# A change to a kernel

A Trainium2 kernel in Tile. Each change is traced through the code before it is run; then its result is given, and at the end why.

## The inputs

From the reference program:

~~~python
D_MODEL = 1024
BATCH = 1
SEQ = 512
DEPTH = 1
DEC_BATCH = 8
DEC_SEQ = 4
PAST_LEN = 1024
PAGE_SIZE = 128
HEAD_DIM = 64
NSA_HEADS = 8
NSA_KV_HEADS = 2
NSA_GROUP = NSA_HEADS // NSA_KV_HEADS
CMP_LEN = 32
CMP_STRIDE = 16
CMP_RATIO = CMP_LEN // CMP_STRIDE
CMP_HIDDEN = 64
SLC_BLOCK = 64
SLC_RATIO = SLC_BLOCK // CMP_STRIDE
N_SELECT = 16
WINDOW = 512
Q_BLOCK = 128
N_KV_SLOTS = 6
GLA_HEADS = 4
GLA_DK = 64
GLA_DV = 128
GLA_LOWRANK = 16
GLA_NORMALIZER = 16.0
GLA_CHUNK = 32
N_BUCKETS = 32
MAX_DISTANCE = 128
D_FF = ((8 * D_MODEL + 767) // 768) * 256
D_PLE = 256
EPS = 1e-6
NEG_INF = -1e30
FORCED_SCORE = 1e9
NSA_Q_DIM = NSA_HEADS * HEAD_DIM
NSA_KV_DIM = N_KV_SLOTS * NSA_KV_HEADS * HEAD_DIM
NSA_GATE_DIM = 3 * NSA_HEADS
GLA_QK_DIM = GLA_HEADS * GLA_DK
GLA_V_DIM = GLA_HEADS * GLA_DV
MIX_WIDTH = NSA_Q_DIM + GLA_V_DIM
IN_SPLITS = (NSA_Q_DIM, NSA_KV_DIM, NSA_GATE_DIM, GLA_QK_DIM, GLA_QK_DIM, GLA_V_DIM, GLA_LOWRANK, GLA_V_DIM)
IN_DIM = sum(IN_SPLITS)
~~~

The reference program's inputs, by name, type and shape:

~~~text
x_prompt: float32 [1, 512, 1024]
x_sample: float32 [8, 4, 1024]
cache_nsa_kv: float32 [1, 80, 128, 4, 2, 64]
cache_win_kv: float32 [1, 8, 512, 2, 2, 64]
state_gla: float32 [1, 8, 4, 64, 128]
page_table: int32 [8, 8]
p_prompt: float32 [1, 1, 512, 256]
p_sample: float32 [1, 8, 4, 256]
norm_mix: float32 [1, 1024]
w_in: float32 [1, 1024, 2856]
cmp_pe: float32 [1, 2, 32, 64]
cmp_w1: float32 [1, 2, 2048, 64]
cmp_w2: float32 [1, 2, 64, 64]
w_gk: float32 [1, 16, 256]
b_gk: float32 [1, 256]
gla_norm: float32 [1, 128]
w_o: float32 [1, 1024, 1024]
norm_ffn: float32 [1, 1024]
w_gate: float32 [1, 1024, 2816]
w_up: float32 [1, 1024, 2816]
w_down: float32 [1, 2816, 1024]
w_ple: float32 [1, 256, 1024]
norm_ple: float32 [1, 1024]
w_ple_gate: float32 [1, 1024, 1024]
rel_bias: float32 [32, 8]
norm_final: float32 [1024]
~~~

## The kernel

This version passes the check below. Parts that the changes do not touch are left out, as marked.

~~~python
from contextlib import ExitStack, nullcontext
import numpy as np
import concourse.bass as bass
import concourse.tile as tile
from concourse import mybir
from concourse._compat import with_exitstack
F32 = mybir.dt.float32
F32R = mybir.dt.float32r
I32 = mybir.dt.int32
AF = mybir.ActivationFunctionType
ALU = mybir.AluOpType
AX = mybir.AxisListType
D = 1024
SEQ = 512
NB = 8
# ... lines 16 to 22 stand in the diff
EPS = 1e-6
BIG = 1e30
FM_GLA = ("qg0", "qg1", "kg0", "kg1", "gg0", "gg1", "gg2", "gg3", "gl")
FM_NSA = ("kc", "vc", "ks", "kw", "q0", "q1", "q2", "q3")
FM = FM_GLA + FM_NSA
@with_exitstack
def kernel_body(ctx: ExitStack, tc: tile.TileContext, i: dict, o: dict):
    nc = tc.nc
    PE, ACT, DVE, POOL, SP = nc.tensor, nc.scalar, nc.vector, nc.gpsimd, nc.sync
    PSUM = bass.MemoryType.PSUM
    def pool(name, bufs=1, space=None, stack=ctx, side=None):
        kw = {"reuse_waits": "tile"}
        if space is not None:
            kw["space"] = space
        if side is not None:
            kw["side"] = side
        return stack.enter_context(tc.tile_pool(name=name, bufs=bufs, **kw))
    cst = pool("cst")
    wp = pool("wp")
    drp = pool("drp", space=bass.MemoryType.DRAM)
    psp = pool("psp", bufs=2, space=PSUM)
    pe, sp = [None], [None]
    def mm(out, lhsT, rhs, start=True, stop=True):
        pe[0] = PE.matmul(out, lhsT, rhs, start=start, stop=stop)
    def proj_ps(name="pj"):
        return psp.tile([128, 512], F32, name=name, tag="pj")
    def load_x(t, hf):
        c0, c1 = HALF[hf]
        for k in range(0, KT, 4):
            SP.dma_start(t[:, k:k + 4, c0:c1], i["xT"][:, k:k + 4, c0:c1])
    def const(name, shape, dtype=F32, src=None):
        t = cst.tile(list(shape), dtype, name="c_" + name)
        SP.dma_start(t, i[name] if src is None else src)
# ... lines 56 to 60 left out
    gcols = cst.tile([128, 4, KT], F32, name="gcols")
# ... lines 62 to 65 left out
    def gather_page(dst, n, src):
        POOL.indirect_dma_start(out=dst, out_offset=None, in_=src.rearrange("a p c -> (a p) c"),
                                in_offset=bass.IndirectOffsetOnAxis(ap=pidx[:, n:n + 1], axis=0))
    def load_page(dst, n, src):
        def go():
            v = SP.value_load(pt[0:1, n:n + 1], min_val=0, max_val=src.shape[0] - 1)
            return SP.dma_start(dst, src[bass.ds(v, 1)].rearrange("a p c -> p (a c)"))
        if len(issued) < 4:
            issued.append(go())
# ... lines 75 to 81 stand in the diff
        count[1] += 1
        sp[0] = SP.dma_start(raw[:, :n], src)
        return raw
    def load_w(src, n, lo=None, dst=None, raw=None):
        raw = fetch(src, n) if raw is None else raw
        if dst is None:
            count[0] += 1
# ... lines 89 to 95 stand in the diff
            DVE.tensor_sub(wl[:, :n], raw[:, :n], wh[:, :n])
        return wh, wl
    def acc3(ps, n, w, wk, xh, xl, xk, hf, start, stop):
        c0, c1 = HALF[hf]
        wh, wl = w
        s = slice(wk * 128, (wk + 1) * 128)
        mm(ps[:, :n], wh[:, s], xh[:, xk, c0:c1], start=start, stop=False)
        mm(ps[:, :n], wh[:, s], xl[:, xk, c0:c1], start=False, stop=False)
        mm(ps[:, :n], wl[:, s], xh[:, xk, c0:c1], start=False, stop=stop)
    def proj(src, nk, xh, xl, hf, w):
        c0, c1 = HALF[hf]
        ps = proj_ps()
        for k in range(nk):
            acc3(ps, c1 - c0, w, k, xh, xl, k, hf, k == 0, k == nk - 1)
# ... lines 110 to 140 left out
    def norm_split(scr, h, bc, hf, g, xh, xl):
        c0, c1 = HALF[hf]
        n = c1 - c0
        r = scr.tile([128, 288], F32, name="nrs", bufs=2)
        ACT.copy(r[:, :n], bc[:, :n])
        for k in range(KT):
            t = scr.tile([128, 288], F32, name="xn", bufs=3)
            gk = gcols[:, g, k:k + 1]
            last = (POOL if k % 2 else DVE).tensor_tensor(t[:, :n], h[:, k, c0:c1], r[:, :n], op=ALU.mult)
            ACT.activation(xh[:, k, c0:c1], t[:, :n], AF.Copy, scale=gk)
            dve = DVE.scalar_tensor_tensor(xl[:, k, c0:c1], t[:, :n], gk, xh[:, k, c0:c1], op0=ALU.mult, op1=ALU.subtract)
# ... lines 152 to 155 left out
    op_ = pool("op", stack=nsa)
    qF = op_.tile([128, NB, 32], F32, name="qF")
    POOL.memset(qF, 0.0)
    KTl = op_.tile([128, NB, 72], F32, name="KTl")
    VT = op_.tile([72, NB, 128], F32, name="VT")
    VCH = op_.tile([32, 2, 2, 64], F32R, name="VCH")
    GT = op_.tile([128, 4, 24], F32, name="GT")
    gate = [op_.tile([128, 4], F32, name=f"gate{z}") for z in range(2)]
# ... lines 164 to 169 stand in the diff
    VHL = ak.tile([128, 4, 4, 2, 64], F32R, name="VHL")
    bia = ak.tile([128, 2496], F32, name="bia")
    band = bia[:, 0:2048].rearrange("p (h c) -> p h c", h=8)
    cb = bia[:, 2048:2496].rearrange("p (h c) -> p h c", h=8)
    rowv = ak.tile([128, 1], F32, name="rowv")
    psa = pool("psa", space=PSUM, stack=att_)
    def g1(name="g1"):
        return psa.tile([128, 512], F32, name=name, tag="sc", bufs=SC)
    xpool = ctx.enter_context(ExitStack())
    xp = pool("xp", stack=xpool, side="right")
    inp = ctx.enter_context(ExitStack())
    xh = xp.tile([128, KT, TT], F32R, name="xh")
    xl = xp.tile([128, KT, TT], F32R, name="xl")
    gx = pool("gx", stack=inp, side="right")
    xt = gx.tile([128, KT * TT], F32, name="x", tag="x")
    x = xt.rearrange("p (k t) -> p k t", k=KT)
    cpool = ctx.enter_context(ExitStack())
    cp = pool("cp", stack=cpool, side="right")
    first = ctx.enter_context(ExitStack())
    np_ = pool("np", stack=first)
    tp_ = pool("tp", stack=first)
# ... lines 191 to 194 left out
    ident = const("ident", (128, 128))
    r_vc = fetch(i["win_fm"][FM.index("vc")], 1024)
    for hf in range(2):
        c0, c1 = HALF[hf]
# ... lines 199 to 218 left out
    SP.dma_start(r31, i["rel"][31:32, :].to_broadcast([128, 8]))
# ... lines 220 to 222 left out
    DVE.tensor_scalar(rel, rel, relm[:, 0:1], relm[:, 1:2], op0=ALU.mult, op1=ALU.add)
# ... lines 224 to 230 left out
    for z in range(3):
        ps = g1("tps")
        mm(ps[0:8, 0:480], rel[0:32, :], ohp[:, 480 * z:480 * z + 480])
        DVE.tensor_copy(tab[:, 480 * z:480 * z + 480], ps[0:8, 0:480])
    tabd = drp.tile([8, 1440], F32, name="tabd")
    w1 = cp.tile([128, 2, 8, 128], F32, name="w1")
    SP.dma_start(w1, i["w1"])
    w2 = cp.tile([128, 64], F32, name="w2")
    SP.dma_start(w2, i["w2"])
    cpv = cp.tile([128, 2, 8, 66], F32, name="cpv")
    SP.dma_start(cpv[:, :, :, 64:66], i["pe"])
    hA = cp.tile([128, NB * 128 + 64], F32, name="hA")
    peb = cp.tile([128, 1], F32, name="peb")
    xc = gx.tile([128, KT * TT], F32, name="xc", tag="x")
    def page_block(b):
# ... lines 246 to 252 stand in the diff
        pg = pages[b]
        for s in range(2):
            ps = g1("cps")
            with tc.issue_after(pe[0].ins):
                for k in range(8):
                    c = s * 128 + k * 16
                    mm(ps[:, :128], w1[:, s, k, :], pg[:, :, c:c + 16], start=k == 0, stop=k == 7)
            tmp = cp.tile([64, 2, 64], F32, name="ctmp", bufs=2)
# ... lines 261 to 263 left out
            ACT.copy(tmp.rearrange("p g (j n) -> p g j n", n=8), pv[64:128])
            ACT.copy(dst.rearrange("p g (j n) -> p g j n", n=8), pv[0:64])
            DVE.tensor_add(dst[:, :, 0:63], dst[:, :, 0:63], tmp[:, :, 1:64])
        if b + 2 < NB:
            pages.append(page_block(b + 2))
    def gelu2(ct, y, h):
        DVE.tensor_scalar_add(h, h, peb[:, 0:1])
        ACT.activation(ct, h, AF.Square)
        DVE.tensor_scalar(ct, ct, 0.044715, 1.0, op0=ALU.mult, op1=ALU.add)
        DVE.tensor_mul(ct, ct, h)
        ACT.activation(ct, ct, AF.Tanh, scale=float(np.sqrt(2.0 / np.pi)))
        DVE.scalar_tensor_tensor(y, ct, 1.0, h, op0=ALU.add, op1=ALU.mult)
    def compress_prompt():
        h = hA[:, 1024:1088]
        for s in range(2):
            ps = g1("cps")
# ... lines 280 to 295 left out
        for g in range(2):
            src = kpp[64 * g:64 * g + 64, 0:32]
# ... lines 298 to 302 left out
        for g in range(2):
            src = vpp[32 * g:32 * g + 32, 0:64]
# ... lines 305 to 321 left out
    def fm_tile(name, evac, w=None, lo=None, then=None):
        w = w or load_w(i["win_fm"][FM.index(name)], 1024, lo)
        for hf in range(2):
            c0, c1 = HALF[hf]
            evac(proj(None, KT, xh, xl, hf, w), hf, c0, c1, c1 - c0)
            if then:
                then(hf)
    def tm_group(gi, evac, lo=None, then=None):
        w = [load_w(i["win_tm"][gi, kk], 1024, lo) for kk in range(2)]
        for t in range(5):
            c0 = 128 * t if t < 4 else TT - 128
            ps = proj_ps()
            for k in range(KT):
                wh, wl = w[k // 4]
                s = slice((k % 4) * 256, (k % 4) * 256 + 256)
                x0, x1 = xh[:, k, c0:c0 + 128], xl[:, k, c0:c0 + 128]
                mm(ps[:, :256], x0, wh[:, s], start=k == 0, stop=False)
                mm(ps[:, :256], x0, wl[:, s], start=False, stop=False)
                mm(ps[:, :256], x1, wh[:, s], start=False, stop=k == KT - 1)
            evac(ps, t)
            if then:
                then(t)
    def ev_c(s):
        raw = cp.tile([128, TT], F32, name="kraw", bufs=2)
# ... lines 346 to 355 left out
    def ev_k(br):
        raw = cp.tile([128, TT], F32, name="kraw", bufs=2)
        def f(ps, hf, c0, c1, n):
            ACT.copy(raw[:, c0:c1], ps[:, :n])
            a = 32 + 512 * br + 256 * hf
            for g in range(2):
                src = ps[64 * g:64 * g + 64, :256]
# ... lines 363 to 371 left out
    def ev_q(r):
        def f(ps, hf, c0, c1, n):
            for g in range(2):
                src = ps[64 * g:64 * g + 64, :256]
                hi = Q[g][64 * g:64 * g + 64, r, 256 * hf:256 * hf + 256]
                lo = Q[g][64 - 64 * g:128 - 64 * g, r, 256 * hf:256 * hf + 256]
# ... lines 378 to 384 left out
    def ev_v(ps, t):
        raw = cp.tile([128, 256], F32, name="vraw", bufs=2)
        if t < 4:
            ACT.copy(raw, ps[:, :256])
            ACT.dma_start(o["kv_tm"][128 * t:128 * t + 128], raw)
            pv = ps[:, :256].rearrange("p (a d) -> p a d", a=4)
            ACT.copy(VHL[:, t, :, 0, :], pv)
            DVE.tensor_sub(VHL[:, t, :, 1, :], pv, VHL[:, t, :, 0, :])
        else:
            ACT.copy(raw[0:32], ps[96:128, :256])
            ACT.dma_start(o["kv_tm"][SEQ:], raw[0:32])
            ACT.dma_start(vnew, raw[0:32])
# ... lines 397 to 399 left out
    def ev_gl(ps, hf, c0, c1, n):
        ACT.copy(glr[32:48, c0:c1], ps[32:48, :n])
        ACT.activation(glr[0:24, c0:c1], ps[0:24, :n], AF.Tanh, scale=0.5)
    def gates():
        sel = cp.tile([24, 12], F32, name="sel")
        SP.dma_start(sel, i["sel"])
        ps = g1("gps")
        for q in range(4):
            PE.transpose(ps[:, 24 * q:24 * q + 24], glr[0:24, 128 * q:128 * q + 128], ident[0:24, 0:24])
        DVE.tensor_scalar(GT.rearrange("p a b -> p (a b)"), ps[:, 0:96], 0.5, 0.5, op0=ALU.mult, op1=ALU.add)
        sgS = cp.tile([24, NS], F32, name="sgS")
        DVE.tensor_scalar(sgS, glr[0:24, SEQ:], 0.5, 0.5, op0=ALU.mult, op1=ALU.add)
        for bg in range(2):
            gs = cp.tile([24, 4, 8, 4], F32, name="gs", bufs=2)
            DVE.tensor_mul(gs, sgS[:, 16 * bg:16 * bg + 16].rearrange("p (b t) -> p b t", t=4)[:, :, None, :].to_broadcast([24, 4, 8, 4]),
                           sel[:, 0:8][:, None, :, None].to_broadcast([24, 4, 8, 4]))
# ... lines 416 to 421 stand in the diff
    block(0)
    fm_tile("ks", ev_k(0))
    flip = tp_.tile([128, 128], F32, name="flip")
    SP.dma_start(flip, i["flip"])
    SP.dma_start(rowv, i["rowv"])
    rv = tp_.tile([128, 2496], F32, name="rv")
# ... lines 428 to 432 left out
    for z in range(5):
        ps = g1("fps")
        c0, c1 = 512 * z, min(512 * z + 512, 2496)
        mm(ps[:, :c1 - c0], flip, rv[:, c0:c1])
        ACT.copy(bia[:, c0:c1], ps[:, :c1 - c0])
    relS = tp_.tile([128, 4, 32], F32, name="relS")
    DVE.tensor_mul(relS[:, 0, :].rearrange("p (h t) -> p h t", t=4), rel[:, :, None].to_broadcast([128, 8, 4]),
                   dlt[:, None, :].to_broadcast([128, 8, 4]))
    DVE.tensor_copy(relS[:, 1:4, :], relS[:, 0:1, :].to_broadcast([128, 3, 32]))
    biasT = tp_.tile([128, 712], F32, name="biasT")
    for a, b in ((0, 512), (512, 712)):
        ps = g1("bps")
        mm(ps[:, 0:b - a], relS.rearrange("p a b -> p (a b)"), ohs[:, a:b])
        ACT.copy(biasT[:, a:b], ps[:, 0:b - a])
    SP.dma_start(biasd, biasT)
    block(1)
    compress_prompt()
    first.close()
    aq = pool("aq", stack=att_)
# ... lines 452 to 463 stand in the diff
    gv = pool("gv", stack=inp, side="right")
    vg = gv.tile([128, 5, 512], F32, name="vg")
    gin = gx.tile([128, KT * TT], F32, name="gin", tag="x")
    qg = gin[:, 0:2 * TT].rearrange("p (a t) -> p a t", a=2)
    kg = gin[:, 2 * TT:4 * TT].rearrange("p (a t) -> p a t", a=2)
    om_n = gin[:, 4 * TT:].rearrange("p (a t) -> p a t", a=4)
    sq_ = pool("sq", stack=inp, side="right")
    pp_ = pool("pp", stack=att_, side="right")
    def ev_scaled(dst, idx, scale):
        def f(ps, hf, c0, c1, n):
            ACT.activation(dst[:, idx, c0:c1], ps[:, :n], AF.Copy, scale=scale)
        return f
    def ev_vg(gi):
        def f(ps, t):
            cs = slice((gi - 1) * 256, gi * 256)
            if t < 4:
                ACT.copy(vg[:, t, cs], ps[:, :256])
            else:
                ACT.copy(vg[0:32, 4, cs], ps[96:128, :256])
        return f
    def ttr(out, in0, in1, init, acc):
        DVE.tensor_tensor_reduce(out=out, in0=in0, in1=in1, scale=1.0, scalar=init, op0=ALU.add, op1=ALU.min, accum_out=acc)
    def unit(qb, g):
        n1 = 128 * (qb + 1)
        nn = min(256, n1)
        nf = n1 - nn
        mn = pp_.tile([128, 4, 8], F32, name="mnp", bufs=2)
        sm = pp_.tile([128, 4, 3, 2], F32, name="smp", bufs=2)
        sc = pp_.tile([128, 4, 3], F32, name="scp", bufs=2)
        POOL.memset(sm, 0.0)
        Ps = []
        def qk(ps, r, a, n):
# ... lines 496 to 506 stand in the diff
            Z = g1("sc")
            for r in range(4):
                qk(Z[:, 32 * r:32 * r + 32], r, 0, 32)
            for r in range(4):
                first(r, Z[:, 32 * r:32 * r + 32])
        for r in range(4):
            hd = 4 * g + r
            P, Pv = Ps[r]
            X = g1("sc")
            if qb == 0:
# ... lines 517 to 521 left out
                S2 = X[:, 32:160], X[:, 160:288]
            else:
                Y = g1("sc")
                if qb == 3:
                    qk(X, r, 32, 512)
                    S2 = X, Y
                else:
                    qk(X[:, :32 + n1], r, 0, 32 + n1)
                    first(r, X[:, 0:32])
                    S2 = X[:, 32:32 + n1], Y[:, :n1]
                qk(Y[:, :n1], r, 544, n1)
            m = mn[:, r, :]
# ... lines 534 to 546 stand in the diff
        DVE.tensor_mul(sc, sc, GT[:, qb, :].rearrange("p (b h r) -> p h r b", b=3, h=2)[:, g])
# ... lines 548 to 557 stand in the diff
            tp = psa.tile([128, 512], F32, name="pT", tag="pT", bufs=PT)
            w = 32 if kt is None else 128
# ... lines 560 to 566 stand in the diff
            DVE.tensor_sub(pl[0:w], tp[0:w], ph[0:w])
            if kt is None:
                vst = VCH[:, g, :, :].rearrange("p a d -> p (a d)")
            else:
# ... lines 571 to 576 stand in the diff
        DVE.tensor_add(om_n[gs_, :, 128 * qb:128 * qb + 128], O[0:64].rearrange("p (r c) -> p r c", r=4),
                       tmp[gs_].rearrange("p (r c) -> p r c", r=4))
    biasS = pp_.tile([128, 712], F32, name="biasS")
    SP.dma_start(biasS, biasd)
    Gm = pp_.tile([128, 128], F32, name="Gm")
    SP.dma_start(Gm, i["Gm"])
    kc = pp_.tile([128, 14], F32, name="kc")
    SP.dma_start(kc, i["kc"])
    SG = []
    def ss(name):
        return psa.tile([128, 512], F32, name=name, tag="ss", bufs=1)
    def s_head(bg):
        P = sq_.tile([128, 1608], F32, name="Ps", bufs=2)
        mn = sq_.tile([128, 8], F32, name="mns", bufs=2)
        sm = sq_.tile([128, 16], F32, name="sms", bufs=2)
        ps = ss("stail")
        for b4 in range(4):
            mm(ps[32 * b4:32 * b4 + 32, 0:72], qF[:, 4 * bg + b4, :], KTl[:, 4 * bg + b4, :])
        DVE.tensor_tensor_reduce(out=P[:, 1536:1600], in0=ps[:, 0:64], in1=biasS[:, 640:704], scale=1.0, scalar=3e38,
                                 op0=ALU.add, op1=ALU.min, accum_out=mn[:, 0:1])
        DVE.tensor_add(P[:, 1600:1608], ps[:, 64:72], biasS[:, 704:712])
        DVE.tensor_reduce(mn[:, 1:3], P[:, 1600:1608].rearrange("p (b t) -> p b t", b=2), axis=AX.X, op=ALU.min)
        pc = P[:, 1536:1600]
        ACT.activation(pc, pc, AF.Exp, bias=mn[:, 0:1], scale=-1.0, accum_out=sm[:, 0:1])
        DVE.reciprocal(sm[:, 1:2], sm[:, 0:1])
        DVE.tensor_scalar_mul(pc, pc, sm[:, 1:2])
        ps = ss("simp")
# ... lines 604 to 618 left out
    def s_chunk(bg, c):
        P, pc, pen, mn, sm = SG[bg]
        ps = ss("sS")
        for b4 in range(4):
            b = 4 * bg + b4
            kt = pp_.tile([128, 512], F32, name="kch", bufs=2)
# ... lines 625 to 638 left out
        elif c == 1:
            DVE.tensor_add(P[:, 896:1024], ps[:, 384:512], biasS[:, 0:128])
            DVE.tensor_tensor_reduce(out=P[:, 512:896].rearrange("p (k c) -> p k c", c=64),
                                     in0=ps[:, 0:384].rearrange("p (k c) -> p k c", c=64),
                                     in1=pen[:, 8:14, None].to_broadcast([128, 6, 64]), scale=1.0,
                                     scalar=mn[:, 3:4], op0=ALU.add, op1=ALU.min, accum_out=mn[:, 7:8])
            pv = P[:, 896:1024].rearrange("p (k c) -> p k c", c=64)
            DVE.tensor_tensor_reduce(out=pv, in0=pv, in1=pen[:, 14:16, None].to_broadcast([128, 2, 64]), scale=1.0,
                                     scalar=mn[:, 7:8], op0=ALU.add, op1=ALU.min, accum_out=mn[:, 4:5])
        else:
            DVE.tensor_tensor_reduce(out=P[:, 1024:1536], in0=ps, in1=biasS[:, 128:640], scale=1.0,
                                     scalar=mn[:, 2:3], op0=ALU.add, op1=ALU.min, accum_out=mn[:, 5:6])
    def s_weights(bg):
        P, pc, pen, mn, sm = SG[bg]
        pieces = ((0, 1024, 1), (1024, 1536, 2), (1600, 1604, 1), (1604, 1608, 2))
        for z, (a, b, br) in enumerate(pieces):
            ACT.activation(P[:, a:b], P[:, a:b], AF.Exp, bias=mn[:, 3 + br:4 + br], scale=-1.0, accum_out=sm[:, 2 + z:3 + z])
# ... lines 656 to 659 left out
        for a, b, br in pieces:
            DVE.tensor_scalar_mul(P[:, a:b], P[:, a:b], sm[:, 11 + br:12 + br])
    def s_scores():
        for bg in range(2):
            s_head(bg)
            for c in range(3):
                yield from s_chunk(bg, c)
            s_weights(bg)
    scores = s_scores()
    def tick(*_):
        next(scores, None)
# ... lines 671 to 696 stand in the diff
    gz = pool("gz", stack=inp, side="right")
    om_g = gz.tile([128, 4, TT], F32, name="om_g")
    sp_ = pool("sp", stack=inp, side="right")
    gp = pool("gp", stack=nsa)
    def ev_silu(idx):
        def f(ps, hf, c0, c1, n):
            t = gz.tile([128, 288], F32, name="sth", bufs=2)
            ACT.activation(t[:, :n], ps[:, :n], AF.Tanh, scale=0.5)
            DVE.scalar_tensor_tensor(om_g[:, idx, c0:c1], t[:, :n], 1.0, ps[:, :n], op0=ALU.add, op1=ALU.mult)
        return f
    def s_values():
        for bg in range(2):
            P = SG[bg][0]
            O = psg.tile([128, 512], F32, name="sO", tag="sO", bufs=1)
            for kg_ in range(4):
                n = min(4, 13 - 4 * kg_)
                tp = proj_ps("sT")
                pT = sp_.tile([128, 512], F32, name="pT", bufs=2)
                for j in range(n):
                    kt = 4 * kg_ + j
                    w = 128 if kt < 12 else 72
                    PE.transpose(tp[0:w, 128 * j:128 * j + 128], P[:, 128 * kt:128 * kt + w], ident)
                if n == 4:
                    (ACT.copy if kg_ % 2 else DVE.tensor_copy)(pT, tp)
                else:
                    DVE.tensor_copy(pT[0:72, 0:128], tp[0:72, 0:128])
                for j in range(n):
                    kt = 4 * kg_ + j
                    w = 128
                    if kt < 8:
                        vt = sp_.tile([128, 4, 128], F32, name="vch", bufs=4)
                        for b4 in range(4):
                            m = 8 * (4 * bg + b4) + kt
                            if b4:
                                load_page(vt[:, b4, :], m, i["pgv"])
                            else:
                                gather_page(vt[:, b4, :], m, i["pgv"])
                    elif kt < 12:
                        vt = sp_.tile([128, 4, 128], F32, name="vch", bufs=4)
                        SP.dma_start(vt, i["winv"][bg, kt - 8])
                    else:
                        vt, w = VT[:, 4 * bg:4 * bg + 4, :], 72
                    with tc.issue_after(pe[0].ins):
                        for b4 in range(4):
                            c = 128 * j + 32 * b4
                            mm(O[32 * b4:32 * b4 + 32, 0:128], pT[0:w, c:c + 32], vt[0:w, b4, :], start=kt == 0, stop=kt == 12)
                    yield
            Os = sp_.tile([128, 128], F32, name="Os", bufs=2)
            ACT.copy(Os, O[:, 0:128])
            tp = g1("sOT")
            PE.transpose(tp[:, 0:128], Os, ident)
            for g in range(2):
                DVE.tensor_copy(om_n[64 * g:64 * g + 64, :, SEQ + 16 * bg:SEQ + 16 * bg + 16].rearrange("p r (b t) -> p b r t", t=4),
                                tp[64 * g:64 * g + 64, 0:128].rearrange("p (b h r t) -> p b h r t", b=4, h=2, r=4)[:, :, g])
# ... lines 751 to 758 stand in the diff
    SP.dma_start(tri4, i["tri4"])
    bmask = gp.tile([128, 8], F32, name="bmask")
    SP.dma_start(bmask, i["bmask"])
    glan = gp.tile([128, 1], F32, name="glan")
    SP.dma_start(glan, i["glan"])
# ... lines 764 to 781 stand in the diff
    kds = gp.tile([128, 2, NS], F32, name="kds")
    Es = gp.tile([128, 2, NS], F32, name="Es")
    POOL.memset(qm, 0.0)
    for ip in range(2):
        cs = slice(ip * 128, ip * 128 + 128)
        sps = g1("sps")
        mm(sps[:, 0:32], ls[0:32, 4, cs], tri4[:, 0, :])
        mm(sps[:, 32:64], ls[0:32, 4, cs], tri4[:, 1, :])
        Ens = gp.tile([128, 2, NS], F32, name="Ens", bufs=1)
        ACT.activation(Es[:, ip, :], sps[:, 0:32], AF.Exp)
        ACT.activation(Ens[:, 0, :], sps[:, 0:32], AF.Exp, scale=-1.0)
        ACT.activation(Ens[:, 1, :], sps[:, 32:64], AF.Exp)
        DVE.tensor_mul(qs[:, ip, :], qg[:, ip, SEQ:], Es[:, ip, :])
        DVE.tensor_mul(ksm[:, ip, :], kg[:, ip, SEQ:], Ens[:, 0, :])
        DVE.tensor_mul(kds[:, ip, :], kg[:, ip, SEQ:], Ens[:, 1, :])
        POOL.tensor_copy(qm[:, ip, :].rearrange("p (b c) -> p b c", c=36)[:, :, 0:4],
                         qs[:, ip, :].rearrange("p (b t) -> p b t", t=4))
    atm = gp.tile([32, 4, 32], F32, name="atm")
    for hh in range(2):
        hp = slice(64 * hh, 64 * hh + 64)
        attps = g1("attps")
        for ip in range(2):
            mm(attps[0:32, ip * 32:ip * 32 + 32], ksm[hp, ip, :], qs[hp, ip, :])
        DVE.tensor_mul(atm[:, hh::2, :], attps[0:32, 0:64].rearrange("p (h c) -> p h c", h=2),
                       tri4[:, 2:3, :].to_broadcast([32, 2, 32]))
    kdTp = g1("kdTp")
    kdT = gp.tile([32, 4, 64], F32, name="kdT")
    for ip in range(2):
        PE.transpose(kdTp[0:32, ip * 128:ip * 128 + 128], kds[:, ip, :], ident)
    DVE.tensor_copy(kdT.rearrange("p a b -> p (a b)"), kdTp[0:32, 0:256])
    vs3 = gp.tile([96, 512], F32R, name="vs3")
    kd3 = gp.tile([96, 4, 128], F32R, name="kd3")
    POOL.memset(kd3.bitcast(F32), 0.0)
    v4 = vg[0:32, 4, :]
    ACT.copy(vs3[0:32], v4)
    ACT.copy(vs3[64:96], v4)
    DVE.tensor_sub(vs3[32:64], v4, vs3[0:32])
    for hd in range(4):
        cs = slice(64 * (hd % 2), 64 * (hd % 2) + 64)
        ACT.copy(kd3[0:32, hd, cs], kdT[:, hd, :])
        ACT.copy(kd3[32:64, hd, cs], kdT[:, hd, :])
        DVE.tensor_sub(kd3[64:96, hd, cs], kdT[:, hd, :], kd3[0:32, hd, cs])
    oi = gp.tile([128, 128], F32, name="oi")
    ois = gp.tile([128, 128], F32, name="ois")
    oiq = psg.tile([128, 512], F32, name="oiq", tag="go", bufs=1)
    for ip in range(2):
        s01 = gp.tile([128, 17, 128], F32, name="s01", tag="S", bufs=2)
        s0, s1 = s01[:, 0:NB], s01[:, NB:2 * NB]
        SP.dma_start(s0, i["s0"][:, ip])
        for hh in range(2):
            hd = 2 * ip + hh
            hp = slice(64 * hh, 64 * hh + 64)
            for b in range(NB):
                mm(oiq[32 * hd:32 * hd + 32, 0:128], qm[hp, ip, 32 * b:32 * b + 32], s0[hp, b, :], start=b == 0, stop=b == NB - 1)
        for z in range(2):
            U = psu.tile([128, 512], F32, name="U", tag="U", bufs=2)
# ... lines 838 to 844 stand in the diff
                DVE.scalar_tensor_tensor(s1[:, b, :], s0[:, b, :], Es[:, ip, 4 * b + 3:4 * b + 4],
                                         U[:, (b % 4) * 128:(b % 4) * 128 + 128], op0=ALU.mult, op1=ALU.add)
        SP.dma_start(o["st_s"][:, ip], s1)
        tick()
    oip = g1("oip")
    for hd in range(4):
        mm(oip[32 * hd:32 * hd + 32, 0:128], atm[:, hd, :], vg[0:32, 4, hd * 128:hd * 128 + 128])
    ACT.copy(ois, oiq[:, 0:128])
    DVE.tensor_add(oi, oip[:, 0:128], ois)
    sst = gp.tile([128, 4], F32, name="sst")
    ACT.activation(ois, oi, AF.Square, accum_out=sst[:, 0:1])
    DVE.tensor_scalar(sst[:, 1:2], sst[:, 0:1], 1.0 / 128, EPS, op0=ALU.mult, op1=ALU.add)
    POOL.tensor_tensor(sst[:, 2:3], sst[:, 1:2], mhalf[:, 0:1], op=ALU.pow)
    DVE.tensor_scalar_mul(oi, oi, sst[:, 2:3])
    oit = g1("oit")
# ... lines 860 to 865 stand in the diff
        cs = slice(ip * 128, ip * 128 + 128)
        bps, rps = g1("bps"), g1("rps")
        for t in range(4):
            mm(bps[:, t * 128:t * 128 + 128], ls[:, t, cs], tri[:, 0, :])
        E = gp.tile([128, SEQ], F32, name="E", bufs=2)
        En = gp.tile([128, SEQ], F32, name="En", bufs=2)
        X = gp.tile([128, SEQ], F32, name="X", bufs=2)
        ACT.activation(E, bps, AF.Exp)
        ACT.activation(En, bps, AF.Exp, scale=-1.0)
        for t in range(4):
            mm(rps[:, t * 128:t * 128 + 128], ls[:, t, cs], tri[:, 1, :])
        ACT.activation(X, rps, AF.Exp)
        DVE.tensor_mul(En, kg[:, ip, :SEQ], En)
        DVE.tensor_mul(X, kg[:, ip, :SEQ], X)
        qe = gp.tile([128, SEQ], F32, name="qe", bufs=2)
        DVE.tensor_mul(qe, qg[:, ip, :SEQ], E)
        kdp = g1("kdp")
        for t in range(4):
            PE.transpose(kdp[:, t * 128:t * 128 + 128], X[:, t * 128:t * 128 + 128], ident)
        S = gp.tile([128, 17, 128], F32, name="S", bufs=2)
        POOL.memset(S[:, 0, :], 0.0)
        kv = kdp.rearrange("p (t c) -> p t c", t=4)
        for c in range(4):
            cp_ = slice(32 * c, 32 * c + 32)
            (ACT.copy if c % 2 else DVE.tensor_copy)(kdz[cp_, :, c, :], kv[cp_])
        tick()
        for t in range(4):
            U = psu.tile([128, 512], F32, name="U", tag="U", bufs=2)
            for c in range(4):
                for hh in range(2):
                    hd = 2 * ip + hh
                    mm(U[64 * hh:64 * hh + 64, 128 * c:128 * c + 128], kdz[:, t, c, 64 * hh:64 * hh + 64],
                       vg[:, t, hd * 128:hd * 128 + 128])
# ... lines 899 to 908 stand in the diff
            attp = g1("att")
            for t in range(4):
                ts = slice(128 * t, 128 * t + 128)
                mm(attp[:, ts], En[hp, ts], qe[hp, ts])
            att = gp.tile([128, 4, 128], F32, name="atts", bufs=2)
            DVE.tensor_mul(att, attp.rearrange("p (t c) -> p t c", t=4),
                           tri[:, 2:3, :].to_broadcast([128, 4, 128]))
            atts.append(att)
        tick()
        for hh in range(2):
            hd = 2 * ip + hh
            hp = slice(64 * hh, 64 * hh + 64)
            SP.dma_start(o["st_p"][hd], S[hp, 16, :])
            op = psu.tile([128, 512], F32, name="U", tag="U", bufs=2) if hh else psg.tile([128, 512], F32, name="go", tag="go", bufs=1)
            for t in range(4):
                ts = slice(128 * t, 128 * t + 128)
                mm(op[:, ts], atts[hh][:, t, :], vg[:, t, hd * 128:hd * 128 + 128], start=True, stop=False)
                for c in range(4):
# ... lines 927 to 932 stand in the diff
            og = gp.tile([128, 4, 128], F32, name="og", bufs=2)
            so = gp.tile([128, 4, 128], F32, name="so", bufs=1)
            st = gp.tile([128, 12], F32, name="gst", bufs=2)
            ACT.activation(so, op.rearrange("p (t c) -> p t c", t=4), AF.Square)
            DVE.tensor_reduce(st[:, 0:4], so, axis=AX.X, op=ALU.add)
            DVE.tensor_scalar(st[:, 4:8], st[:, 0:4], 1.0 / 128, EPS, op0=ALU.mult, op1=ALU.add)
            POOL.tensor_tensor(st[:, 8:12], st[:, 4:8], mhalf, op=ALU.pow)
            DVE.tensor_mul(og, op.rearrange("p (t c) -> p t c", t=4),
                           st[:, 8:12][:, :, None].to_broadcast([128, 4, 128]))
            tick()
            ogp = g1("ogp")
            with tc.issue_after(pe[0].ins):
                for t in range(4):
                    PE.transpose(ogp[:, t * 128:t * 128 + 128], og[:, t, :], ident)
            DVE.scalar_tensor_tensor(om_g[:, hd, 0:SEQ], ogp, glah[:, 0:1], om_g[:, hd, 0:SEQ],
                                     op0=ALU.mult, op1=ALU.mult)
# ... lines 949 to 961 stand in the diff
    h = hp_.tile([128, KT, TT], F32, name="h")
    xh = hp_.tile([128, KT, TT], F32R, name="xh3", tag="xh")
    xl = hp_.tile([128, KT, TT], F32R, name="xl3", tag="xl")
    third.append(pool("wx"))
    count[0] = count[1] = 0
    fp = pool("fp")
    psf = pool("psf", space=PSUM)
# ... lines 969 to 975 stand in the diff
        c0, c1 = HALF[hf]
        n = c1 - c0
        DVE.tensor_add(h[:, mt, c0:c1], h[:, mt, c0:c1], ps[:, :n])
        sq_add(fp, acc[hf], h[:, mt, c0:c1], mt == 0)
    def new_acc():
        return [fp.tile([128, 288], F32, name="acc2", bufs=4) for _ in range(2)]
    def stats(hf):
        return rstd(fp, nm, [acc[hf]], hf)
    def norm(dg, hf, g):
        norm_split(fp, h, bcast(nm, dg, hf), hf, g, xh, xl)
    def resident(src, n, mt, tag):
        dst = [wr.tile([128, n], F32R, name=f"{tag}{z}{mt}") for z in "hl"]
        return load_w(src, n, POOL if mt % 2 else None, dst)
    acc = new_acc()
    w = w_wo
    own = {mt: [wr.tile([128, 1024], F32R, name=f"wo{z}{mt}") for z in "hl"] for mt in (7, 6, 5, 2, 3, 4)}
    load_x(h, 0)
    w += [load_w(i["wo"][mt], 1024, POOL if mt % 2 else None, own[mt]) for mt in range(2, KT)]
    load_x(h, 1)
    dg = [None, None]
# ... lines 996 to 1003 stand in the diff
                with tc.issue_after(pe[0].ins):
                    norm(dg[0], 0, 1)
        dg[hf] = stats(hf)
    res.close()
    xpool.close()
    hid = ctx.enter_context(ExitStack())
    hd_ = pool("hd", stack=hid, side="right")
    hh = hd_.tile([128, NFF, TT], F32R, name="hh")
    hl = hd_.tile([128, NFF, TT], F32R, name="hl")
    for mt in range(NFF):
        wg = load_w(i["wg"][mt], 1024)
        wu = load_w(i["wu"][mt], 1024)
        if 2 <= mt < 18:
            with tc.issue_after(sp[0].ins):
                if mt < 10:
                    SP.dma_start(o["wk"][mt - 2], i["wink"][mt - 2])
                else:
                    z = mt - 10
                    SP.dma_start(o["wv"][z // 4, z % 4], i["winv"][z // 4, z % 4])
        for hf in range(2):
            c0, c1 = HALF[hf]
            n = c1 - c0
            pg, pu = pk("pg"), pk("pu")
            for ps, w in ((pg, wg), (pu, wu)):
                for k in range(KT):
                    acc3(ps, n, w, k, xh, xl, k, hf, k == 0, k == KT - 1)
                if mt == 0 and hf == 0 and w is wg:
# ... lines 1031 to 1041 left out
    for mt in range(KT):
# ... lines 1043 to 1082 left out
    def finish(dg, hf):
        c0, c1 = HALF[hf]
# ... lines 1085 to 1088 left out
        for k in range(0, KT, 2):
            y = pl_.tile([128, 2, 288], F32, name="y", bufs=4)
            for j in range(2):
                src, gk = h[:, k + j, c0:c1], gcols[:, 3, k + j:k + j + 1]
# ... lines 1093 to 1098 left out
    for hf in (1, 0):
        c0, c1 = HALF[hf]
        n = c1 - c0
        for mt in range(KT):
            pg, pp = pk("pg"), pk("pp")
# ... lines 1104 to 1129 left out
def _bucket(n):
    n = np.maximum(n, 0)
    nf = np.maximum(n, 1).astype(np.float32)
# ... lines 1133 to 1141 left out
    same = j // 32 == i // 32
    c["tri"] = np.stack([(same & (j <= i)) / 16.0, (same & (j > i)) / 16.0, same & (j <= i)], 1).astype(f)
    j, i = j[:32], i[:, :32]
    same = j // 4 == i // 4
# ... lines 1146 to 1172 left out
def _layout(z):
# ... lines 1174 to 1185 left out
    gl = np.zeros((D, 128), f)
# ... lines 1187 to 1244 left out
~~~

## The check

Each version is built for the chip and then run in the instruction-level simulator with its race detector on. The run must end, and the outputs must be finite and agree with the reference within bounds. A version can fail by a data race, a semaphore race, a deadlock, NaN or inf, wrong values, a read of memory that it has not written, or a refusal by the build. The simulator fills memory that was never written with NaN and refuses most reads of bytes that still belong to an earlier tile. Tile gives a tile its slot at its first write; tiles of one tag take their slots in the order in which the code first writes them, while other ready work may be reordered; a deadlock over slots is found when the kernel is built.

## Change 1, to the kernel above

~~~diff
--- before.py
+++ after.py
@@ -16,7 +16,7 @@
 NT = 4
 NS = NB * NT
 TT = SEQ + NS
-WRAW, PT, SC = 2, 2, 2
+PT, SC, NP = 2, 2, 6
 HALF = ((0, 256), (256, TT))
 KT = D // 128
 NFF = 22
@@ -75,7 +75,7 @@
         else:
             with tc.issue_after(issued[-4].ins):
                 issued.append(go())
-    third, count = [], [0, 0]
+    third, count = [], [0, 0, 0]
     def fetch(src, n):
         own, b = (third[0], 1) if third and count[1] % 3 == 0 else (wp, 2)
         raw = own.tile([128, 1024], F32, name="wraw", bufs=b)
@@ -89,7 +89,10 @@
             own, b = (third[0], 1) if third and count[0] % 3 == 0 else (wp, 2)
             dst = [own.tile([128, 1024], F32R, name=name, bufs=b) for name in ("wh", "wl")]
         wh, wl = dst
-        ACT.copy(wh[:, :n], raw[:, :n])
+        if lo is POOL:
+            POOL.tensor_scalar(wh[:, :n], raw[:, :n], 1.0, 0.0, op0=ALU.mult, op1=ALU.add)
+        else:
+            ACT.copy(wh[:, :n], raw[:, :n])
         if lo is POOL:
             POOL.tensor_tensor(wl[:, :n], raw[:, :n], wh[:, :n], op=ALU.subtract)
         else:
@@ -164,6 +167,7 @@
     glr = op_.tile([64, TT], F32, name="glr")
     vnew = drp.tile([NS, 256], F32, name="vnew")
     biasd = drp.tile([128, 712], F32, name="biasd")
+    lsd = drp.tile([128, 5, 256], F32, name="lsd")
     att_ = ctx.enter_context(ExitStack())
     ak = pool("ak", stack=att_)
     KD = [[ak.tile([128, 1056], F32R, name=f"KD{z}{g}") for g in range(2)] for z in range(2)]
@@ -246,7 +250,10 @@
         pg = xc[:, 2048 * (b % 2):2048 * (b % 2) + 2048].rearrange("p (j c) -> p j c", j=8)
         with tc.issue_after(last.ins):
             for j in range(8):
-                gather_page(pg[:, j, :], b * 8 + j, i["pgc"])
+                if j % 2:
+                    load_page(pg[:, j, :], b * 8 + j, i["pgc"])
+                else:
+                    gather_page(pg[:, j, :], b * 8 + j, i["pgc"])
         return pg
     pages = [page_block(b) for b in range(2)]
     def block(b):
@@ -416,6 +423,23 @@
             ps = g1("gsp")
             mm(ps[:, 0:4], gs.rearrange("p b h t -> p (b h t)"), sel[:, 8:12])
             DVE.tensor_copy(gate[bg], ps[:, 0:4])
+    def decays():
+        wgk = cp.tile([64, 256], F32, name="wgk")
+        SP.dma_start(wgk[32:49, :], i["wgk"])
+        ls = cp.tile([128, 5, 256], F32, name="ls")
+        zm = cp.tile([128, 5, 256], F32, name="zm")
+        POOL.memset(ls[:, 4, :], 0.0)
+        POOL.memset(zm[:, 4, :], 0.0)
+        for t in range(5):
+            n = 128 if t < 4 else 32
+            ps = g1("zps")
+            mm(ps[:n, :256], glr[32:49, 128 * t:128 * t + n], wgk[32:49, :])
+            ACT.activation(ls[:n, t, :], ps[:n, :256], AF.Abs)
+            ACT.activation(ls[:n, t, :], ls[:n, t, :], AF.Exp, scale=-1.0)
+            DVE.tensor_scalar(zm[:n, t, :], ps[:n, :256], 0.0, None, op0=ALU.min)
+        ACT.activation(ls, ls, AF.Ln, bias=1.0)
+        DVE.tensor_sub(ls, zm, ls)
+        ACT.dma_start(lsd, ls)
     fm_tile("kc", ev_c(0), w_kc)
     fm_tile("vc", ev_c(1), load_w(None, 1024, raw=r_vc))
     SP.dma_start(tabd, tab)
@@ -452,12 +476,13 @@
     Q = [aq.tile([128, 4, SEQ], F32R, name=f"Q{g}") for g in range(2)]
     fm_tile("kw", ev_k(1))
     block(2)
+    fm_tile("gl", ev_gl)
+    decays()
     tm_group(0, ev_v, then=lambda t: block({1: 3, 3: 4}[t]) if t in (1, 3) else None)
     for r in range(3):
         fm_tile(f"q{r}", ev_q(r))
         block(5 + r)
     fm_tile("q3", ev_q(3))
-    fm_tile("gl", ev_gl)
     gates()
     compress_pages()
     cpool.close()
@@ -496,11 +521,9 @@
             for z in range(2):
                 mm(ps, Q[g][:, r, 128 * qb:128 * qb + 128], KD[z][g][:, a:a + n], start=z == 0, stop=z == 1)
         for r in range(4):
-            if qb > 1 or r % 2 == 0:
-                Pt = pp_.tile([128, 1088], F32, name="Pp", bufs=5)
-            off = 0 if qb > 1 else (32 + 2 * n1) * (r % 2)
-            P = Pt[:, off:off + 32 + 2 * n1]
-            Ps.append((P, P[:, 32:32 + 2 * n1].rearrange("p (b c) -> p b c", b=2)))
+            P = pp_.tile([128, 544], F32, name="Pp", bufs=NP)
+            P1 = P[:, 32 + n1:32 + 2 * n1] if qb < 2 else pp_.tile([128, 512], F32, name="Pq", bufs=5)[:, 0:n1]
+            Ps.append((P, (P[:, 32:32 + n1], P1)))
         def first(r, C):
             ttr(Ps[r][0][:, 0:32], C, cb[:, 4 * g + r, 24 - 8 * qb:56 - 8 * qb], 3e38, mn[:, r, 0:1])
         if qb == 3:
@@ -534,13 +557,13 @@
             for b in range(2):
                 if nf:
                     DVE.tensor_reduce(m[:, 3 + b:4 + b], S2[b][:, :nf], axis=AX.X, op=ALU.min)
-                ttr(Pv[:, b, nf:], S2[b][:, nf:], band[:, hd, 256 - nn:], m[:, 3 + b:4 + b] if nf else 3e38, m[:, 1 + b:2 + b])
+                ttr(Pv[b][:, nf:], S2[b][:, nf:], band[:, hd, 256 - nn:], m[:, 3 + b:4 + b] if nf else 3e38, m[:, 1 + b:2 + b])
             ACT.activation(P[:, 0:32], P[:, 0:32], AF.Exp, bias=m[:, 0:1], scale=-1.0, accum_out=sm[:, r, 0, 0:1])
             for b in range(2):
                 if nf:
-                    ACT.activation(Pv[:, b, :nf], S2[b][:, :nf], AF.Exp, bias=m[:, 1 + b:2 + b], scale=-1.0,
+                    ACT.activation(Pv[b][:, :nf], S2[b][:, :nf], AF.Exp, bias=m[:, 1 + b:2 + b], scale=-1.0,
                                    accum_out=sm[:, r, 1 + b, 0:1])
-                ACT.activation(Pv[:, b, nf:], Pv[:, b, nf:], AF.Exp, bias=m[:, 1 + b:2 + b], scale=-1.0,
+                ACT.activation(Pv[b][:, nf:], Pv[b][:, nf:], AF.Exp, bias=m[:, 1 + b:2 + b], scale=-1.0,
                                accum_out=sm[:, r, 1 + b, 1:2])
         DVE.tensor_reduce(sc, sm, axis=AX.X, op=ALU.add)
         DVE.reciprocal(sc, sc)
@@ -548,10 +571,12 @@
         if qb == 0:
             DVE.tensor_scalar_mul(sc[:, :, 0], sc[:, :, 0], rowv[:, 0:1])
         for r in range(4):
-            P, Pv = Ps[r]
+            P = Ps[r][0]
             DVE.tensor_scalar_mul(P[:, 0:32], P[:, 0:32], sc[:, r, 0:1])
-            DVE.tensor_scalar_mul(Pv[:, 0], Pv[:, 0], sc[:, r, 1:2])
-            POOL.tensor_scalar(Pv[:, 1], Pv[:, 1], sc[:, r, 2:3], 1.0, op0=ALU.mult, op1=ALU.mult)
+        for r in range(4):
+            Pv = Ps[r][1]
+            DVE.tensor_scalar_mul(Pv[0], Pv[0], sc[:, r, 1:2])
+            POOL.tensor_scalar(Pv[1], Pv[1], sc[:, r, 2:3], 1.0, op0=ALU.mult, op1=ALU.mult)
         O = psa.tile([128, 512], F32, name="pO", tag="pO", bufs=1)
         blocks = [(None, None)] + [(kt, b) for b in range(2) for kt in range(qb + 1)]
         for z, (kt, b) in enumerate(blocks):
@@ -560,7 +585,7 @@
             for r in range(4):
                 P, Pv = Ps[r]
                 PE.transpose(tp[0:w, 128 * r:128 * r + 128],
-                             P[:, 0:32] if kt is None else Pv[:, b, 128 * kt:128 * kt + 128], ident)
+                             P[:, 0:32] if kt is None else Pv[b][:, 128 * kt:128 * kt + 128], ident)
             ph = pp_.tile([128, 512], F32R, name="ph", bufs=3)
             pl = pp_.tile([128, 512], F32R, name="pl", bufs=3)
             ACT.copy(ph[0:w], tp[0:w])
@@ -571,6 +596,8 @@
                 vst = VHL[:, kt, 2 * b + g, :, :].rearrange("p a d -> p (a d)")
             mm(O, vst, ph[0:w], start=z == 0, stop=False)
             mm(O, vst, pl[0:w], start=False, stop=z == len(blocks) - 1)
+            if z % 4 == 2:
+                tick()
         tmp = pp_.tile([128, 512], F32, name="pOt", bufs=1)
         gs_ = slice(64 * g, 64 * g + 64)
         ACT.copy(tmp[gs_], O[64:128])
@@ -671,26 +698,24 @@
     tick()
     unit(3, 0)
     fm_tile("kg0", ev_scaled(kg, 0, 1.0), lo=POOL, then=tick)
+    unit(3, 1)
     unit(0, 0)
-    unit(3, 1)
+    unit(0, 1)
     fm_tile("kg1", ev_scaled(kg, 1, 1.0), lo=POOL, then=tick)
-    unit(0, 1)
     unit(2, 0)
     fm_tile("qg0", ev_scaled(qg, 0, 0.125), lo=POOL, then=tick)
+    tm_group(1, ev_vg(1), lo=POOL, then=tick)
+    tick()
+    unit(1, 0)
     fm_tile("qg1", ev_scaled(qg, 1, 0.125), lo=POOL, then=tick)
-    unit(1, 0)
-    tm_group(1, ev_vg(1), lo=POOL, then=tick)
     unit(2, 1)
     unit(1, 1)
     tm_group(2, ev_vg(2), lo=POOL, then=tick)
     tick()
-    tick()
-    tick()
-    tick()
     for _ in scores:
         pass
     att_.close()
-    psu = pool("psu", space=PSUM, stack=inp)
+    psu = pool("psu", space=PSUM)
     psg = pool("psg", space=PSUM, stack=inp)
     def g1(name="g1"):
         return psg.tile([128, 512], F32, name=name, tag="g1", bufs=2)
@@ -751,8 +776,6 @@
     values = s_values()
     def tick(*_):
         next(values, None)
-    wgk = gp.tile([64, 256], F32, name="wgk")
-    SP.dma_start(wgk[32:49, :], i["wgk"])
     tri = gp.tile([128, 3, 128], F32, name="tri")
     SP.dma_start(tri, i["tri"])
     tri4 = gp.tile([32, 3, 32], F32, name="tri4")
@@ -764,18 +787,7 @@
     glah = gp.tile([128, 1], F32, name="glah")
     DVE.tensor_scalar_mul(glah, glan, 0.5)
     ls = gp.tile([128, 5, 256], F32, name="ls")
-    POOL.memset(ls[:, 4, :], 0.0)
-    zm = gp.tile([128, 5, 256], F32, name="zm", tag="S", bufs=2)
-    for t in range(5):
-        n = 128 if t < 4 else 32
-        ps = g1("zps")
-        mm(ps[:n, :256], glr[32:49, 128 * t:128 * t + n], wgk[32:49, :])
-        ACT.activation(ls[:n, t, :], ps[:n, :256], AF.Abs)
-        ACT.activation(ls[:n, t, :], ls[:n, t, :], AF.Exp, scale=-1.0)
-        DVE.tensor_scalar(zm[:n, t, :], ps[:n, :256], 0.0, None, op0=ALU.min)
-    ACT.activation(ls, ls, AF.Ln, bias=1.0)
-    for a, b, n in ((0, 4, 128), (4, 5, 32)):
-        DVE.tensor_sub(ls[:n, a:b, :], zm[:n, a:b, :], ls[:n, a:b, :])
+    SP.dma_start(ls, lsd)
     qs = gp.tile([128, 2, NS], F32, name="qs")
     qm = gp.tile([128, 2, 36 * NB], F32, name="qm")
     ksm = gp.tile([128, 2, NS], F32, name="ksm")
@@ -838,7 +850,7 @@
             for hh in range(2):
                 hd = 2 * ip + hh
                 vb = gp.tile([96, 4, 128], F32R, name="vb", tag="atts", bufs=2)
-                POOL.tensor_tensor(vb, vs3[:, hd * 128:hd * 128 + 128][:, None, :].to_broadcast([96, 4, 128]),
+                DVE.tensor_tensor(vb, vs3[:, hd * 128:hd * 128 + 128][:, None, :].to_broadcast([96, 4, 128]),
                                    bmask[0:96, 4 * z:4 * z + 4][:, :, None].to_broadcast([96, 4, 128]), op=ALU.mult)
                 mm(U, kd3[:, hd, :], vb.rearrange("p b d -> p (b d)"), start=hh == 0, stop=hh == 1)
             for b in range(4 * z, 4 * z + 4):
@@ -860,6 +872,11 @@
     PE.transpose(oit[:, 0:128], oi, ident)
     og_s = gp.tile([128, 128], F32, name="og_s")
     ACT.activation(og_s, oit[:, 0:128], AF.Copy, scale=glah[:, 0:1])
+    def split_o(k, hf):
+        c0, c1 = HALF[hf]
+        src = om_n[:, k, c0:c1] if k < 4 else om_g[:, k - 4, c0:c1]
+        ACT.copy(xh2[:, k, c0:c1], src)
+        DVE.tensor_sub(xl2[:, k, c0:c1], src, xh2[:, k, c0:c1])
     kdz = gp.tile([128, 4, 4, 128], F32, name="kdz")
     POOL.memset(kdz, 0.0)
     for ip in range(2):
@@ -899,10 +916,15 @@
             for c in range(4 * t, 4 * t + 4):
                 DVE.scalar_tensor_tensor(S[:, c + 1, :], S[:, c, :], E[:, 32 * c + 31:32 * c + 32],
                                          U[:, (c % 4) * 128:(c % 4) * 128 + 128], op0=ALU.mult, op1=ALU.add)
+            tick()
         for j in range(2):
             fm_tile(f"gg{2 * ip + j}", ev_silu(2 * ip + j), lo=POOL, then=tick)
         if ip:
+            xh2 = xp.tile([128, KT, TT], F32R, name="xh2", tag="xh")
+            xl2 = xp.tile([128, KT, TT], F32R, name="xl2", tag="xl")
             w_wo = [load_w(i["wo"][mt], 1024) for mt in range(2)]
+            for k in range(6):
+                split_o(k, 0)
         atts, ops = [], []
         for hh in range(2):
             hp = slice(64 * hh, 64 * hh + 64)
@@ -927,6 +949,10 @@
                     mm(op[32 * c:32 * c + 32, ts], qe[hp, 128 * t + 32 * c:128 * t + 32 * c + 32],
                        S[hp, 4 * t + c, :], start=False, stop=True)
             ops.append(op)
+        if ip:
+            part = psu.tile([128, 512], F32, name="pk", tag="U", bufs=2)
+            for k in range(6):
+                acc3(part, HALF[0][1], w_wo[0], k, xh2, xl2, k, 0, k == 0, False)
         for hh in range(2):
             hd = 2 * ip + hh
             op = ops[hh]
@@ -949,13 +975,10 @@
     for _ in values:
         pass
     DVE.tensor_mul(om_g[:, :, SEQ:], om_g[:, :, SEQ:], og_s.rearrange("p (h t) -> p h t", h=4))
-    xh2 = xp.tile([128, KT, TT], F32R, name="xh2", tag="xh")
-    xl2 = xp.tile([128, KT, TT], F32R, name="xl2", tag="xl")
-    for c0, c1 in HALF:
-        for k in range(KT):
-            src = om_n[:, k, c0:c1] if k < 4 else om_g[:, k - 4, c0:c1]
-            ACT.copy(xh2[:, k, c0:c1], src)
-            DVE.tensor_sub(xl2[:, k, c0:c1], src, xh2[:, k, c0:c1])
+    for k in (6, 7):
+        split_o(k, 0)
+    for k in range(KT):
+        split_o(k, 1)
     nsa.close()
     inp.close()
     hp_ = pool("hp")
@@ -969,7 +992,9 @@
     res = ctx.enter_context(ExitStack())
     wr = pool("wr", stack=res, side="right")
     def pk(name="pk"):
-        return psf.tile([128, 512], F32, name=name, tag="pk", bufs=4)
+        count[2] += 1
+        own, tag = (psu, "U") if count[2] % 2 else (psf, "pk")
+        return own.tile([128, 512], F32, name=name, tag=tag, bufs=2)
     def nm(name):
         return psf.tile([128, 512], F32, name=name, tag="nm", bufs=2)
     def residual(mt, hf, ps, acc):
@@ -996,8 +1021,8 @@
     for hf in range(2):
         for mt in range(KT):
             c0, c1 = HALF[hf]
-            ps = pk()
-            for k in range(KT):
+            ps, done = (part, 6) if mt + hf == 0 else (pk(), 0)
+            for k in range(done, KT):
                 acc3(ps, c1 - c0, w[mt], k, xh2, xl2, k, hf, k == 0, k == KT - 1)
             residual(mt, hf, ps, acc)
             if hf and mt == 0:
~~~

### Trace

1. The diff, in order.
- Constants: `WRAW` goes, `NP = 6` is new. `count` gets a third entry.
- `load_w`: `wh` on POOL when `lo is POOL`.
- `lsd`: new DRAM tile.
- `page_block`: odd `j` use `load_page` on SP.
- `decays()`: new, with `wgk`, `ls`, `zm` in `cp`, PSUM tag `sc`; `fm_tile("gl")` moves before it.
- `unit`: `Pp` is now [128,544] x 6, new tag `Pq` [128,512] x 5, split scaling loop, a tick at `z % 4 == 2`.
- Unit order changes; `psu` moves to `ctx`.
- Late decay block becomes `SP.dma_start(ls, lsd)`; `vb` moves to DVE.
- `split_o`, early `xh2`/`xl2`, early `part` in tag `U`, a tick per `t`.
- `pk` alternates `psu` and `psf`, 2 buffers each.

2. `POOL.tensor_scalar(wh..., raw..., 1.0, 0.0, mult, add)`. Both operands are in SBUF and begin at partition 0, so the rule that GpSimd cannot touch PSUM is not met. POOL already wrote the F32R `wl` on this path. The next POOL instruction reads `wh`, from the same partitions, under Tile's dependency. With `lo` None the else branches run as before. Closed.

3. Does `load_page` fetch the same bytes as the gather? For b=0, j=1, n=1 the destination is `pg[:, 1, :]`, 128 x 256, and the source is one page viewed as `p (a c)` with a=1. The gather views the same array as `(a p) c`. `s_values` uses the two calls interchangeably with one index `m`, so index conventions agree. Last trip: b=7, j=7, n=63. `issue_after(last.ins)` binds only instructions on `last`'s engine, so SP is not held by it. Tile still makes the first write of `xc` wait for the release of `x` in tag `x`. For b=2 the half of `xc` is reused; block(0)'s matmuls read it earlier in the trace, so that hazard is tracked. The SP queue waits only on earlier work, and `issued[-4]` is always an earlier DMA. The setup of `pt` and `issued` is not printed.

4. `decays`: does every byte of `ls` and `zm` have a writer before `ACT.activation(ls, ls, AF.Ln, bias=1.0)` and the subtraction? Trips t=0..3 write 128 rows. For t=4, n=32 writes rows 0..31 and the two memsets of `[:, 4, :]` cover the rest, where Ln(1)=0 and 0-0=0. So `lsd` is finite and full. `glr[32:49]`: `ev_gl` writes rows 32..47 for both halves, columns 0..543. Row 48 has its writer in a line left out. Between the old place of `gl` and the old reader all shown code lacks such a write; the remaining omitted candidates stand mostly before the new call. `wgk[32:49]` starts at the same partition. `g1` still means the `psa` version, tag `sc`. The later `ls` load reads `lsd` after its only writer through a tracked DRAM tile. Closing `cp` is covered by the release of the DMA source.

5. `unit` shapes. qb=0: n1=128, P uses 32+256=288 columns. qb=1: n1=256, `P[:, 288:544]` ends at 544 exactly. qb=2: P uses 416 and `Pq` 384. qb=3: 544 and 512. Four `Pp` and at most four `Pq` live in a unit, against 6 and 5. For qb=3 the first writes are r=0..3 through `first`, then `Pq` in r order. The next unit's third `Pp` waits for an earlier unit's transposes, all earlier in program order. No circle of slots.

6. Space for `pp`: before 5 x 4352 = 21760 bytes, after 6 x 2176 + 5 x 2048 = 23296, up 1536. Left side at that point: wp 24576, op 11072, ak 35104, aq 16384, together 87136. Right side printed: xp 34816, gx 17408, gv 10240, sq about 13000, pp about 45300, together about 120800. That makes about 207900 of about 212992 bytes, with `cst` and scratch in left-out lines not included. The margin is narrow and the total cannot be formed. The `cp` growth of 11264 bytes falls before `pp` opens.

7. Ticks inside `unit`: blocks for qb=0 number 3, so z=2 ticks once; qb=3 has 9, ticking at z=2 and z=6. `tick` is defined before `unit(3, 0)`. The tick's matmuls go to tag `ss`, while `O` accumulates in `pO`. PSUM banks: pj 2, sc 2, pT 2, pO 1, ss 1, total 8. The Trainium skill says `first_mm` clears only its own bank, so `O` keeps its bits. Exhaustion is harmless through `next(scores, None)`, and the closing loop drains. Reordered units write disjoint columns of `om_n`.

8. PSUM after `att_.close()`: pj 2, U 2, g1 2, sO 1, go 1, total 8. After `inp.close()` `psg` is gone: pj 2, U 2, pk 2, nm 2, total 8. `psu` was opened below `psg`, so the closing order holds.

9. `vb` on DVE: `vs3` and `bmask[0:96]` both start at partition 0, same quadrant, so the skill's hang clause for two SBUF inputs is not met. Output F32R, as other DVE writes.

10. Early `xh2`: is `xh` still needed? Its slot passes at `split_o(0, 0)` when ip=1, after both `gg2` and `gg3`, the last readers; `gl` now runs far earlier. k=0..3 read `om_n[:, k, 0:256]`, finished by the units; `s_values` writes columns from 512 on. k=4,5 read `om_g` 0 and 1, finished when ip=0 ended. k=6,7 and all of half 1 are split after ip=1, the drained `values` and the `og_s` multiply. Every part of `xh2` is written before its read.

11. `part`: slots of U at ip=1 run t0:0, t1:1, t2:0, t3:1, op(hh=1):0, part:1. So `part` waits for the DVE reads of U at t=3, earlier in the trace. k=0..5 start the group; later `done` is 6 and k=6,7 add with start False, stop at k=7. No other tile takes that bank until `residual` reads it. `w_wo[0]` stays in `wp`, and the loads between carry `dst`. Accumulation survives.

12. `pk`: first call has count 1 and takes U slot 0, freed by op; the second takes psf. Pairs `pg, pu` split one to each tag, two buffers each, four in all as before. Users in left-out lines get alternating tags.

13. The added tick per `t` runs `s_values` earlier; `sT` is copied to `pT` before its yields, and `values` is drained before the final splits.

14. No fault follows from the printed lines. The riskiest access is the split accumulation in `part` across pool closes, closed by `psu` being on `ctx` and `range(done, KT)`. What remains open is the SBUF margin of step 6. The version is expected to pass.

Verdict before the run: it passes the check (chance of passing: 78 in 100).

### Result

The version passed the check.

## Why change 1 passed

A near version deadlocked:

~~~text
DeadlockException: Deadlock detected!
Tile wraw_6082 (needed by I-6083, InstDMACopy from kernel.py::83) is waiting for a slot of tag 'wraw' (without tag= or offset=, a tile's tag is its name) of pool 'wp' (bufs=2); all of that tag's slots are held by wraw_6070, wraw_6074.
Tile sT_5982 (needed by I-5984, InstMatmult from kernel.py::743) is waiting for a slot of tag 'pj' of pool 'psp' (bufs=2); all of that tag's slots are held by pk_5916, pk_5917.
If the tiles on a line above must be live at the same time, raise bufs= for their tag or give some of them another tag.
  line 1265, in kernel: with tile.TileContext(nc) as tc:
~~~

From that version to this one:

~~~diff
--- before.py
+++ after.py
@@ -76,5 +76,5 @@
             with tc.issue_after(issued[-4].ins):
                 issued.append(go())
-    third, count = [], [0, 0]
+    third, count = [], [0, 0, 0]
     def fetch(src, n):
         own, b = (third[0], 1) if third and count[1] % 3 == 0 else (wp, 2)
@@ -716,5 +716,5 @@
         pass
     att_.close()
-    psu = pool("psu", space=PSUM, stack=inp)
+    psu = pool("psu", space=PSUM)
     psg = pool("psg", space=PSUM, stack=inp)
     def g1(name="g1"):
@@ -951,8 +951,7 @@
             ops.append(op)
         if ip:
-            part = [proj_ps("pk") for _ in w_wo]
-            for ps, w in zip(part, w_wo):
-                for k in range(6):
-                    acc3(ps, HALF[0][1], w, k, xh2, xl2, k, 0, k == 0, False)
+            part = psu.tile([128, 512], F32, name="pk", tag="U", bufs=2)
+            for k in range(6):
+                acc3(part, HALF[0][1], w_wo[0], k, xh2, xl2, k, 0, k == 0, False)
         for hh in range(2):
             hd = 2 * ip + hh
@@ -994,5 +993,7 @@
     wr = pool("wr", stack=res, side="right")
     def pk(name="pk"):
-        return psf.tile([128, 512], F32, name=name, tag="pk", bufs=4)
+        count[2] += 1
+        own, tag = (psu, "U") if count[2] % 2 else (psf, "pk")
+        return own.tile([128, 512], F32, name=name, tag=tag, bufs=2)
     def nm(name):
         return psf.tile([128, 512], F32, name=name, tag="nm", bufs=2)
@@ -1021,5 +1022,5 @@
         for mt in range(KT):
             c0, c1 = HALF[hf]
-            ps, done = (part[mt], 6) if mt + hf * KT < 2 else (pk(), 0)
+            ps, done = (part, 6) if mt + hf == 0 else (pk(), 0)
             for k in range(done, KT):
                 acc3(ps, c1 - c0, w[mt], k, xh2, xl2, k, hf, k == 0, k == KT - 1)
~~~

The weak place is the early accumulation `part`: its bank is held from the six early `acc3` calls until `residual` in the next phase. In between, `tick()` and `for _ in values` still run `s_values`, which takes `proj_ps("sT")`.

In the near version `part = [proj_ps("pk") for _ in w_wo]` took both slots of tag `pj`. The message shows exactly this: `sT_5982` waits for `pj`, held by `pk_5916` and `pk_5917`. Their readers come later in the code than the drained `values` and depend on it: `residual` adds into `h`, which lies on the released bytes of `VT`, still read by `s_values`; so neither slot can come free. The `wraw` line is likely a knock-on, since the later weight loads sit behind that work.

Here `part = psu.tile(..., tag="U", bufs=2)` leaves `pj` alone. After `part`, the printed code takes no `U` tile until `pk()`. The first such call takes the slot of `op`; the next `U` call follows the `residual` that reads `part`. `psu = pool("psu", space=PSUM)` keeps the pool open past `inp.close()`, and `pk` shares `U` with two `psf` slots, so PSUM stays at 8 banks. The message shows which tiles hold the slots; that a slot returns only after all accessors of its tile is how Tile releases tiles, and the message does not state it.

On a chip. No chip run of this version is shown, and a pass in the simulator leaves that open.

The trace in hindsight. Step 11 decided it: `part` keeps its own bank, "No other tile takes that bank until `residual` reads it", with step 8 on the pool's life. Step 13 touches the `sT` path but does not name the danger of a tile held in `pj` across a tick. One figure is low: step 6's pp "about 45300"; the printed tiles sum to 45728 with padding, so both sides give 208384 of about 212800, before `cst` and left-out tiles. Step 4's row 48 rested on left-out lines and a guess ("mostly before the new call"); step 3's `pt` and `issued` also stood in left-out lines, as that step says. Step 11's slot numbers hold only relative to one another: `ip=0` takes five `U` tiles after an even count, so a plain rotation would give t0 slot 1 and `part` slot 0, with the same order of reuse. The pass settles the space doubt of step 6 and, for the simulator, the row 48 doubt.

To carry over. When a change starts an accumulation early and finishes it phases later, list every tile first written in its tag between the two points, generator ticks included, and check that a slot is left and the pool stays open.
